# A change to a kernel

A Trainium2 kernel in raw Bass. Each change is traced through the code before it is run; then its result is given, and at the end why.

## The inputs

From the reference program:

~~~python
D_MODEL = 1024
BATCH = 1
SEQ = 256
DEPTH = 2
N_A_LAYERS = DEPTH // 2
N_B_LAYERS = DEPTH - N_A_LAYERS
N_META = 16
EPS = 1e-6
NEG_INF = -1e30
D_FF = 2816
GLA_HEADS = 4
GLA_DK = D_MODEL // 2 // GLA_HEADS
GLA_DV = D_MODEL // GLA_HEADS
GLA_QK = GLA_HEADS * GLA_DK
GLA_V = GLA_HEADS * GLA_DV
GLA_RANK = 16
GLA_TAU = 16.0
GLA_IN = 2 * GLA_QK + 2 * GLA_V + GLA_RANK
CHUNK = 64
N_Q_HEADS = 16
N_KV_HEADS = 4
HEAD_DIM = 64
GROUP = N_Q_HEADS // N_KV_HEADS
WINDOW = 128
ROT_DIM = HEAD_DIM // 4
ROPE_THETA = 500000.0
DEPTH_2 = 1
HG_HEADS = 4
HG_DK = 128
HG_DV = 128
HG_KEY_WIDTH = HG_HEADS * HG_DK
HG_WIDTH = HG_HEADS * HG_DV
HG_CHUNK = 64
MB_HEADS = 8
MB_DH = 64
MB_WIDTH = MB_HEADS * MB_DH
MB_BLOCK = 256
MB_TOPK = 3
MB_QCHUNK = 16
REL_BUCKETS = 32
REL_MAX_DIST = 128
N_GROUPS = 4
EXPERTS_PER_GROUP = 8
N_EXPERTS = N_GROUPS * EXPERTS_PER_GROUP
TOP_K = 2
EXPERT_HIDDEN = 512
MOE_BLOCK = 128
DN_ALPHA = (2.0 * DEPTH_2) ** 0.25
DN_BETA = (8.0 * DEPTH_2) ** -0.25
def setup_inputs(seed=0):
    out = dict(first_inputs(seed))
    for name, value in second_inputs(seed + 1).items():
        if name != "x":
            out[name + "_2"] = value
    return out
def setup_inputs(seed=0):
    import zlib
    import numpy as np
    out = dict(_drawn_inputs(seed))
    spreads = {}
    factors = {'gla_norm': 2.706,
     'kv_norm': 3.182,
     'swa_sinks': 8.0,
     'b_in_2': 8.0,
     'lb_logits_2': 7.995,
     'hg_norm_g_2': 3.565,
     'rel_bias_2': 3.22,
     'b_group_2': 38.335,
     'b_expert_2': 24.197,
     'ln2_b_2': 2.809}
    for name, (base, spread) in spreads.items():
        noise = np.random.default_rng([zlib.crc32(name.encode()), seed]).standard_normal(out[name].shape)
        drawn = base * np.exp(spread * noise) if base else spread * noise
        out[name] = __import__('jax').numpy.asarray(drawn.astype(out[name].dtype))
    for name, factor in factors.items():
        out[name] = (out[name] * factor).astype(out[name].dtype)
    return out
~~~

## The kernel

This version passes the check below. Parts that the changes do not touch are left out, as marked.

~~~python
from contextlib import ExitStack
import numpy as np
import concourse.bass as bass
from concourse import mybir
F32 = mybir.dt.float32
F32R = mybir.dt.float32r
I32 = mybir.dt.int32
U32 = mybir.dt.uint32
ALU = mybir.AluOpType
ACT = mybir.ActivationFunctionType
AX = mybir.AxisListType.X
P = 128
D = 1024
KT = D // P
SEQ = 256
META = 16
TA = SEQ + META
FF = 2816
FT = FF // P
EPS = 1e-6
# ... lines 21 to 23 left out
NEG = -1e30
# ... lines 25 to 29 left out
RAW = 2
PARTS = 4
UNIT = 2 * KT * P
OUT_UNIT = FT * P
HALF = OUT_UNIT // 2
# ... lines 35 to 48 left out
def constants():
# ... lines 50 to 54 left out
    part = np.where(d < 8, i + 8, i - 8)
# ... lines 56 to 71 left out
    own = np.where(t <= s, 0, NEG)
# ... lines 73 to 89 left out
class Stream:
    def __init__(self):
        self.n = 0
    def take(self, n):
        first, self.n = self.n, self.n + n
        return first
class Tiles:
    def __init__(self, uses, banks, n):
        self.banks, self.base = banks, {b: uses[b] for b in banks}
        for i in range(n):
            uses[banks[i % len(banks)]] += 1
    def at(self, i, it=0, body=0):
        b = self.banks[i % len(self.banks)]
        return b, self.base[b] + i // len(self.banks) + it * (body // len(self.banks))
def two_blocks(nc, xT, w_units, w_out_units, w_gate_up, w_down, table, levels, params, rows, out):
    ctx = ExitStack()
    with ctx:
        def sb(name, shape, dt=F32):
            return ctx.enter_context(nc.sbuf_tensor(name, shape, dt))
        def sem(name):
            return ctx.enter_context(nc.semaphore(name))
# ... lines 111 to 113 left out
        zg = sb("zg", [P, KT * TA])
        sq = sb("sq", [P, 2, TA])
        acc = sb("acc", [P, TA])
        var = sb("var", [P, TA])
        std = sb("std", [P, TA])
        rs = sb("rs", [P, TA])
        kT = sb("kT", [P, 2, TA])
        vs = sb("vs", [P, 3, 256])
        small = sb("small", [P, 320])
        cst = sb("cst", [P, NC_COLS])
        par = sb("par", [P, NP_COLS])
        halfg = sb("halfg", [P, 96])
# ... lines 126 to 128 left out
        with before_moe as early:
            def eb(name, shape, dt=F32):
                return early.enter_context(nc.sbuf_tensor(name, shape, dt))
            raw = eb("raw", [P, RAW * OUT_UNIT])
            w_hi = eb("w_hi", [P, PARTS * HALF], F32R)
            w_lo = eb("w_lo", [P, PARTS * HALF], F32R)
            with ExitStack() as ffn_only:
                hid_hi = ffn_only.enter_context(nc.sbuf_tensor("hid_hi", [P, FT * TA], F32R))
                hid_lo = ffn_only.enter_context(nc.sbuf_tensor("hid_lo", [P, FT * TA], F32R))
# ... lines 138 to 141 left out
        ps = [ctx.enter_context(nc.psum_tensor(f"ps{b}", [P, 512], F32)) for b in range(8)]
        bias_rows = nc.dram_tensor("bias_rows", [8, P * 384], F32, kind="Internal").ap()
        def C(name, a=0, b=None, parts=slice(0, P)):
            at, n = C_COLS[name]
            return cst[parts, at + a:at + (n if b is None else b)]
# ... lines 147 to 158 left out
        def tile(buf, m, t, w=TA):
            return buf[:, m * w:m * w + t]
# ... lines 161 to 228 left out
        consts_in, params_in, x_in, levels_in, rows_in, ln2_in = (
            sem(n) for n in ("consts_in", "params_in", "x_in", "levels_in", "rows_in", "ln2_in"))
        bias_out, bias_in, out_stored = sem("bias_out"), sem("bias_in"), sem("out_stored")
        full = [sem(f"full{b}") for b in range(8)]
        evac = [sem(f"evac{b}") for b in range(8)]
        landed = [sem(f"landed{s}") for s in range(RAW)]
        hi_made, lo_made, hw_made = sem("hi_made"), sem("lo_made"), sem("hw_made")
        e_landed = [sem(f"e_landed{s}") for s in range(2 * EXP_UNITS)]
        half_begun = sem("half_begun")
        exp_begun = sem("exp_begun")
# ... lines 239 to 244 stand in the diff
        act_chain, dve_chain = sem("act_chain"), sem("dve_chain")
        soft_made, decay_in, decay_made = (sem(n) for n in ("soft_made", "decay_in", "decay_made"))
        q_roped, neg_max, exp_made, p_ready = (sem(n) for n in ("q_roped", "neg_max", "exp_made", "p_ready"))
        lb_in, lb_exp = sem("lb_in"), sem("lb_exp")
        hg_arg, hg_ln, lvl_in, lvl_exp, lvl_ready = (
            sem(n) for n in ("hg_arg", "hg_ln", "lvl_in", "lvl_exp", "lvl_ready"))
        ln_in, centred, ln_squared, x2_ready = (sem(n) for n in ("ln_in", "centred", "ln_squared", "x2_ready"))
        route_in, route_exp, m_ready, table_ready = (
            sem(n) for n in ("route_in", "route_exp", "m_ready", "table_ready"))
        p_made, pw_made, pw_turned, parts_made, moved = (
            sem(n) for n in ("p_made", "pw_made", "pw_turned", "parts_made", "moved"))
        y_zeroed, silu_made, y_done = (sem(n) for n in ("y_zeroed", "silu_made", "y_done"))
        fin_centred, fin_squared, fin_var, fin_std, out_ready = (
# ... lines 258 to 263 stand in the diff
            plan[f"out{n}"] = (units.take(KT), Tiles(uses, MAIN, KT))
        def tiles(name, banks, n):
            plan[name] = Tiles(uses, banks, n)
        tiles("stat0", [7], 1)
        tiles("bias", [4, 5, 6], 8)
# ... lines 269 to 282 left out
        plan["gout"] = (units.take(4), Tiles(uses, MAIN, 8))
        tiles("stat3", [7], 1)
        tiles("stat4", [7], 1)
        ffn_plan(1)
        tiles("stat5", [7], 1)
# ... lines 288 to 294 stand in the diff
        plan["sq"] = (units.take(4), Tiles(uses, MAIN, 8))
        tiles("qrot", [4, 5], 8)
        tiles("ss", MAIN, 32)
# ... lines 298 to 324 left out
        N_UNITS = units.n
# ... lines 326 to 330 left out
        for key, val in plan.items():
# ... lines 332 to 334 left out
            first = val[0]
# ... lines 336 to 347 left out
        for kind, _, first, n in runs:
            for u in range(first, first + n):
                is_out[u] = bool(kind)
        def half_size(u):
            return HALF if is_out[u] else UNIT // 2
        def raw_slot(u, a, n):
            return raw[:, (u % RAW) * OUT_UNIT + a:(u % RAW) * OUT_UNIT + a + n]
        def part(w, c, a, n):
            return w[:, (c % PARTS) * HALF + a:(c % PARTS) * HALF + a + n]
        @block.sync
        def _(sp):
            sp.dma_start(h[:, :], xT).then_inc(x_in, 16)
            sp.dma_start(par[:, :], params).then_inc(params_in, 16)
            def load(kind, row, u, it=0):
                n = OUT_UNIT if kind else UNIT
                src = (w_out_units if kind else w_units)[bass.ds(row + RAW * it, 1), :, :]
# ... lines 364 to 366 left out
            for kind, row, first, n in runs:
# ... lines 368 to 372 left out
                row, first, n = row + head, first + head, n - head
# ... lines 374 to 378 left out
            def load_expert(e, slot, wait=None):
                for i in range(EXP_UNITS):
                    if wait is not None:
                        sp.wait_ge(exp_begun, wait + i)
                    if i < 4:
                        src = w_gate_up[bass.ds(e, 1), 2 * P * i:2 * P * (i + 1), :]
                    else:
                        src = w_down[bass.ds(e, 1), 2 * P * (i - 4):2 * P * (i - 3), :]
                    at = slot * EXP_UNITS + i
                    sp.dma_start(ring[:, at * UNIT:(at + 1) * UNIT].rearrange("p (k n) -> p k n", k=2),
                                 src.rearrange("a (k p) n -> p (a k) n", p=P)).then_inc(e_landed[at], 16)
# ... lines 390 to 400 left out
        def _(pool):
            for i in (5, 6, 7):
                pool.wait_ge(evac[plan["bias"].at(i)[0]], plan["bias"].at(i)[1] + 1)
# ... lines 404 to 409 left out
            for i in range(8):
                src = bias_rows[i, 127:127 + P * 383].rearrange("(p n) -> p n", p=P)[:, 0:SEQ]
                pool.dma_start(b_bias[:, i * SEQ:(i + 1) * SEQ], src).then_inc(bias_in, 16)
# ... lines 413 to 419 left out
        def _(pe):
            def mm(out_ap, lhsT, rhs, start, stop):
                return nc.tensor.matmul(out_ap, lhsT, rhs, start=start, stop=stop, skip_group_check=True)
# ... lines 423 to 425 left out
            def free(t):
                if not isinstance(t[1], int) or t[1] > 0:
                    pe.wait_ge(evac[t[0]], t[1])
                return ps[t[0]]
            def taken(t):
                pe.wait_ge(evac[t[0]], t[1] + 1)
            def arrive(u, j, it=0):
                c = 2 * u + j
                pe.wait_ge(lo_made, c + 1 + 2 * RAW * it)
                return c
            def three(out_ap, hi, lo, moving_hi, moving_lo, start, stop):
# ... lines 437 to 443 stand in the diff
                        c = arrive(u, j // (n_tiles // 2), it)
                    bank = free(t)
                    for k in range(kt):
                        a = (j % (n_tiles // 2) * kt + k) * P
                        x = slice((at + k) * TA, (at + k) * TA + w)
                        if x_base is not None and j == 0:
                            pe.wait_ge(x_ready, x_base + k + 1)
                        first, m = three(bank[:, 0:w], part(w_hi, c, a, P), part(w_lo, c, a, P),
                                         src[0][:, x], src[1][:, x], k == 0, k == kt - 1)
# ... lines 453 to 459 stand in the diff
                    for k in range(KT):
                        if k % 4 == 0:
                            c = arrive(u, k // 4)
                        x = slice(k * TA + a, k * TA + a + n)
                        first, m = three(bank[0:n, 0:256], src[0][:, x], src[1][:, x],
                                         part(w_hi, c, k % 4 * 256, 256), part(w_lo, c, k % 4 * 256, 256),
                                         k == 0, k == KT - 1)
# ... lines 467 to 513 stand in the diff
                stat(0, TA)
                for i in range(8):
                    t = plan["bias"].at(i)
                    bank = free(t)
# ... lines 518 to 534 stand in the diff
                bank = free(t)
                mm(bank[:, 0:TA], W("w_gate", i * GDK, (i + 1) * GDK, slice(0, RANK)), g_lr[0:RANK, :],
                   True, True).then_inc(full[t[0]], 1)
# ... lines 538 to 554 left out
            for i in range(GH):
# ... lines 556 to 559 left out
                turn(bank[0:META, 256:384], g_kw[:, i * TA + SEQ:(i + 1) * TA]).then_inc(full[t[0]], 1)
# ... lines 561 to 587 left out
            for i in range(GH):
                taken(plan["o"].at(2 * i + 1))
                t = plan["gst"].at(i)
                bank = free(t)
                mm(bank[:, 0:TA], C("ones"), tile(g_sq, 2 * i, TA), True, False)
# ... lines 593 to 614 stand in the diff
                    taken(plan["sq"][1].at(i))
                    t = plan["qrot"].at(i)
# ... lines 617 to 626 stand in the diff
                S, TT, V = (plan[x] for x in names)
                def scores(g):
                    done(g)
# ... lines 630 to 650 left out
                for g in range(groups):
                    if g + 1 < groups:
                        scores(g + 1)
                    for u in range(4):
# ... lines 655 to 657 left out
                        pe.wait_ge(p_ready, first + 4 * g + u + 1)
# ... lines 659 to 668 left out
            attend(("ss", "sT", "sv"), 8, 0, a_p, TA, a_pT,
                   lambda g, hs, n: s_q[hs, g * SEQ + n * P:g * SEQ + (n + 1) * P],
                   lambda g, hs, key, size: kT[hs, g // 4, key:key + size],
                   lambda g, b, key, size: vs[0:size, key // P, (2 * (g // 4) + b) * 64:(2 * (g // 4) + b) * 64 + 64],
                   lambda n: swa_segs[n],
# ... lines 674 to 683 stand in the diff
                if LEVELS[n]:
                    pe.wait_ge(lvl_ready, n + 1)
                for p in range(2):
# ... lines 687 to 730 left out
            for i in range(4):
# ... lines 732 to 734 left out
                mm(bank[:, 0:SEQ], C("ones"), b_sq[:, i * SEQ:(i + 1) * SEQ], True, True).then_inc(full[t[0]], 1)
# ... lines 736 to 859 left out
        def _(act):
            chain, ahead = [0], [0]
            def did(ins):
                ins.then_inc(act_chain, 1)
                chain[0] += 1
            def own():
                act.wait_ge(act_chain, chain[0])
# ... lines 867 to 887 stand in the diff
            def operands(n, w, gain_of, also=None):
                for m in range(KT):
                    if n:
                        act.wait_ge(h_ready, 8 * (n // 2 - 1) + m + 1)
                    if also is not None:
                        high(m, tile(h, m, w), w, hid_hi, scale=also(m))
# ... lines 894 to 899 stand in the diff
            def root(t, src, dst):
                act.wait_ge(evac[t[0]], t[1] + 1)
# ... lines 902 to 921 stand in the diff
                    tg = T.at(2 * j, it, 4)
                    act.wait_ge(evac[tg[0]], tg[1] + 1)
                    nc.scalar.activation(tile(sg, j, w), tile(sg, j, w), ACT.Silu).then_inc(gate_silu, 1)
                with act.Fori(0, FT // 2 - 1) as it:
# ... lines 926 to 937 stand in the diff
            split_to(plan["in0"][0] + 1)
            act.wait_ge(lb_in, 2)
            nc.scalar.activation(small[:, 0:8], small[:, 0:8], ACT.Exp).then_inc(lb_exp, 1)
# ... lines 941 to 961 left out
            nc.scalar.activation(g_e2, g_e1, ACT.Ln, bias=C("ones", 0, 1)).then_inc(soft_made, 1)
            act.wait_ge(decay_in, 1)
            nc.scalar.activation(g_e0, g_b, ACT.Exp, scale=1.0 / 16).then_inc(decay_made, 1)
            nc.scalar.activation(g_e1, g_b, ACT.Exp, scale=-1.0 / 16).then_inc(decay_made, 1)
            act.wait_ge(decay_in, 2)
            nc.scalar.activation(g_e2, g_e2, ACT.Exp, scale=1.0 / 16).then_inc(decay_made, 1)
# ... lines 968 to 1054 left out
            for i in range(4):
# ... lines 1056 to 1059 left out
                nc.scalar.activation(b_kf[:, i * SEQ:(i + 1) * SEQ], bank[:, 0:SEQ], ACT.Sigmoid, scale=-1.0,
                                     bias=small[:, 12 + i:13 + i]).then_inc(evac[t[0]], 1)
# ... lines 1062 to 1079 left out
            for i in range(4):
# ... lines 1081 to 1083 left out
                nc.scalar.activation(b_a[:, i * SEQ:(i + 1) * SEQ], bank[:, 0:SEQ], ACT.Copy).then_inc(evac[t[0]], 1)
# ... lines 1085 to 1088 left out
            h3 = h[:, :].rearrange("p (m t) -> p m t", m=KT)[:, :, 0:SEQ]
            z3 = zg[:, :].rearrange("p (m t) -> p m t", m=KT)[:, :, 0:SEQ]
            act.wait_ge(centred, 1)
            nc.scalar.activation(z3, h3, ACT.Square).then_inc(ln_squared, 1)
            root(plan["lnvar"].at(0), var[:, 0:SEQ], std[:, 0:SEQ])
            for i in range(4):
                t = plan["xtok"].at(i)
                nc.scalar.activation(m_x[:, (i // 2) * D + (i % 2) * 512:(i // 2) * D + (i % 2) * 512 + 512],
                                     filled(t)[:, :], ACT.Copy).then_inc(evac[t[0]], 1)
# ... lines 1098 to 1104 left out
            nc.scalar.activation(m_xT, filled(t)[:, :], ACT.Copy).then_inc(evac[4], 1)
            with act.Fori(0, n_pairs) as pair:
                for s in range(2):
# ... lines 1108 to 1110 left out
                    nc.scalar.activation(m_sg, ps[5][:, 0:256], ACT.Silu).then_inc(silu_made, 1)
                    act.wait_ge(full[6], E_BASE[6] + b + 1)
                    nc.scalar.activation(m_hT, ps[6][:, 0:256], ACT.Copy).then_inc(ht_made, 1)
                    nc.scalar.activation(m_pT, ps[6][:, 256:512], ACT.Copy).then_inc(evac[6], 1)
                    act.wait_ge(full[4], E_BASE[4] + b + 1)
                    nc.scalar.activation(m_xT, ps[4][:, :], ACT.Copy).then_inc(evac[4], 1)
# ... lines 1117 to 1121 left out
            nc.scalar.activation(small[:, 104:106], small[:, 102:104], ACT.Sqrt).then_inc(fin_std, 1)
            for p in range(2):
                act.wait_ge(out_ready, p + 1)
                act.dma_start(out[0, p * P:(p + 1) * P, :], m_o[:, p * D:(p + 1) * D]).then_inc(out_stored, 16)
# ... lines 1126 to 1132 stand in the diff
                chain[0] += 1
                return chain[0]
            def own(c=None):
                dve.wait_ge(dve_chain, chain[0] if c is None else c)
            def then(ins):
                did(ins)
                own()
            def filled(t):
                dve.wait_ge(full[t[0]], t[1] + 1)
# ... lines 1142 to 1157 stand in the diff
            def to_x(m, src, w):
                dst = tile(x_hi, m, w), tile(x_lo, m, w)
                then(v.tensor_copy(dst[0], src))
                low_part(dst, src).then_inc(x_ready, 1)
            def add_square(n, m, w):
                q = 8 * (n // 2) + m
                dve.wait_ge(sq_made, q + 1)
# ... lines 1165 to 1171 stand in the diff
                v.tensor_scalar(mid, bank[:, 0:w], 1.0 / mean_of, eps, ALU.mult, ALU.add).then_inc(evac[t[0]], 1)
                stds[0] += 1
# ... lines 1174 to 1180 stand in the diff
                src = tile(h, m, w) if src is None else src
                hi = tile(dst[0], m, w).bitcast(F32)
                if factor is None:
                    e = v.tensor_tensor(tile(dst[1], m, w), src, hi, ALU.subtract)
                else:
                    e = v.scalar_tensor_tensor(tile(dst[1], m, w), src, factor, hi, ALU.mult, ALU.subtract)
                e.then_inc(x_ready, 1)
# ... lines 1188 to 1221 stand in the diff
                    tg, tu = T.at(2 * j, it, 4), T.at(2 * j + 1, it, 4)
                    at = it * (2 * TA) + j * TA
                    cols = slice(at, at + w) if isinstance(it, int) else bass.ds(at, w)
                    g, x = tile(sg, j, w), tile(hw, j, w)
                    dve.wait_ge(full[tg[0]], tg[1] + 1)
                    v.tensor_tensor(g, ps[tg[0]][:, 0:w], rs[:, 0:w], ALU.mult).then_inc(evac[tg[0]], 1)
                    dve.wait_ge(full[tu[0]], tu[1] + 1)
                    v.tensor_tensor(x, ps[tu[0]][:, 0:w], rs[:, 0:w], ALU.mult).then_inc(evac[tu[0]], 1)
                    mine(tu)
                    dve.wait_ge(gate_silu, FT * n + 2 * it + j + 1)
                    v.tensor_tensor(hid_hi[:, cols], x, g, ALU.mult)
# ... lines 1233 to 1246 stand in the diff
            did(v.tensor_tensor(small[:, 0:4], l0, small[:, 8:12], ALU.subtract))
            v.tensor_tensor(small[:, 4:8], l1, small[:, 8:12], ALU.subtract).then_inc(lb_in, 1)
            v.tensor_scalar(halfg[:, :], W("gains"), 0.5, None, ALU.mult).then_inc(lb_in, 1)
# ... lines 1250 to 1256 stand in the diff
            sum_squares(TA)
            split_to(plan["in0"][0] + 1)
            inverse_rms(0, TA)
# ... lines 1260 to 1271 left out
            for i in range(8):
                t = plan["r"][1].at(i)
                split_to(plan["r"][0] + i // 2 + 1)
                v.tensor_tensor(tile(g_r, i, TA), filled(t)[:, 0:TA], rs[:, :], ALU.mult).then_inc(evac[t[0]], 1)
                if i == 1:
# ... lines 1277 to 1282 stand in the diff
                        v.tensor_scalar(tile(g_b, n, TA), filled(t)[:, 0:TA], W("b_gate", n, n + 1), None, ALU.add)\
                            .then_inc(evac[t[0]], 1)
            mine(plan["gate"].at(3))
# ... lines 1286 to 1298 left out
            v.tensor_tensor(e4[:, :, SEQ:TA], b4[:, :, TA - 1:TA].to_broadcast([P, GH, META]), b4[:, :, SEQ:TA],
                            ALU.subtract).then_inc(decay_in, 1)
# ... lines 1301 to 1359 left out
            for i in range(GH):
                r = tile(g_kw, i, TA)
                stds[0] += 1
                dve.wait_ge(std_made, stds[0])
# ... lines 1364 to 1381 left out
            for i in range(2):
                t = plan["ks"][1].at(i)
                v.tensor_tensor(tile(s_kraw, i, TA), filled(t)[:, 0:TA], rs[:, :], ALU.mult).then_inc(evac[t[0]], 1)
            split_to(plan["in2"][0])
            for i in range(2):
                t = plan["krot"].at(i)
                bank = filled(t)
                v.tensor_tensor(tile(s_krot, i, TA), bank[:, 0:TA], C("sin"), ALU.mult).then_inc(evac[t[0]], 1)
# ... lines 1390 to 1399 left out
            def rotate(i):
# ... lines 1401 to 1406 left out
                v.tensor_tensor(x, bank[:, 0:SEQ], C("sin", 0, SEQ), ALU.mult).then_inc(evac[t[0]], 1)
# ... lines 1408 to 1410 left out
            for j in range(4):
                split_to(plan["sq"][0] + j + 1)
                for i in (2 * j, 2 * j + 1):
# ... lines 1414 to 1419 stand in the diff
            rotate(6)
            rotate(7)
            def attend(names, groups, first, pb, pitch, widths, mask_of, sinks, between=None):
# ... lines 1423 to 1444 left out
                for g in range(groups):
# ... lines 1446 to 1448 left out
                    dve.wait_ge(exp_made, first + g + 1)
# ... lines 1450 to 1469 left out
            for i in range(8):
                last = v.tensor_tensor(b_bias[:, i * SEQ:(i + 1) * SEQ], b_bias[:, i * SEQ:(i + 1) * SEQ], C("ninf"), ALU.add)
# ... lines 1472 to 1497 left out
            for n in range(8):
# ... lines 1499 to 1504 left out
                if n < 7:
                    last = v.tensor_tensor(d3[:, :, 1, :], b3[:, :, 1, :], ref, ALU.subtract)
                else:
                    last = v.tensor_copy(d3[:, :, 1, :], b3[:, :, 1, :])
# ... lines 1509 to 1578 left out
            h3 = h[:, :].rearrange("p (m t) -> p m t", m=KT)[:, :, 0:SEQ]
# ... lines 1580 to 1823 left out
~~~

## The check

Each version is built for the chip and then run in the instruction-level simulator with its race detector on. The run must end, and the outputs must be finite and agree with the reference within bounds. A version can fail by a data race, a semaphore race, a deadlock, NaN or inf, wrong values, a read of memory that it has not written, or a refusal by the build. The simulator fills memory that was never written with NaN and refuses most reads of bytes that still belong to an earlier tile.

## Change 1, to the kernel above

~~~diff
--- before.py
+++ after.py
@@ -239,6 +239,7 @@
         ht_made, w_taken, yhi_made = sem("ht_made"), sem("w_taken"), sem("yhi_made")
         sq_made, sq_used, std_made = sem("sq_made"), sem("sq_used"), sem("std_made")
         squared, sums_made = sem("squared"), sem("sums_made")
+        eps_set, eps_made, turned_back = sem("eps_set"), sem("eps_made"), sem("turned_back")
         xhi_made, scaled = sem("xhi_made"), sem("scaled")
         gate_silu, hid_made = sem("gate_silu"), sem("hid_made")
         x_ready, h_ready = sem("x_ready"), sem("h_ready")
@@ -258,6 +259,7 @@
             sem(n) for n in ("fin_centred", "fin_squared", "fin_var", "fin_std", "out_ready"))
         units, uses = Stream(), [0] * 8
         MAIN = [0, 1, 2, 3]
+        G_INDEX = {0: 0, 1: 2, 2: 3, 3: 5}
         plan = {}
         def ffn_plan(n):
             plan[f"in{n}"] = (units.take(FT), Tiles(uses, MAIN, 2 * FT))
@@ -288,7 +290,7 @@
         tiles("stat6", [7], 1)
         plan["ks"] = (units.take(1), Tiles(uses, MAIN, 2))
         tiles("krot", [4, 5], 2)
-        plan["vs"] = (units.take(1), Tiles(uses, MAIN, 3))
+        plan["vs"] = (units.take(1), Tiles(uses, [2, 3, 0], 3))
         ffn_plan(2)
         tiles("stat7", [7], 1)
         tiles("stat8", [7], 1)
@@ -437,7 +439,24 @@
                 first = mm(out_ap, hi, moving_hi, start, False)
                 mm(out_ap, hi, moving_lo, False, False)
                 return first, mm(out_ap, lo, moving_hi, False, stop)
-            def project(u, T, i, src, w, it=0, body=0, kt=KT, n_tiles=2, at=0, x_base=None):
+            def project_as_made(u, T, i, src, w, x_base):
+                ts = [T.at(i), T.at(i + 1)]
+                cs = [arrive(u, j) for j in range(2)]
+                banks = [free(t) for t in ts]
+                for k in range(KT):
+                    x = slice(k * TA, k * TA + w)
+                    pe.wait_ge(x_ready, x_base + k + 1)
+                    for j in range(2):
+                        first, m = three(banks[j][:, 0:w], part(w_hi, cs[j], k * P, P), part(w_lo, cs[j], k * P, P),
+                                         src[0][:, x], src[1][:, x], k == 0, k == KT - 1)
+                        if (k, j) in ((0, 0), (KT - 1, 1)):
+                            first.then_inc(half_begun, 1)
+                        if k == KT - 1:
+                            m.then_inc(full[ts[j][0]], 1)
+            def project(u, T, i, src, w, it=0, body=0, kt=KT, n_tiles=2, at=0, x_base=None, between=None):
+                if x_base is not None and n_tiles == 2:
+                    project_as_made(u, T, i, src, w, x_base)
+                    return
                 for j in range(n_tiles):
                     t = T.at(i + j, it, body)
                     if j % (n_tiles // 2) == 0:
@@ -453,7 +472,9 @@
                         if j % (n_tiles // 2) == 0 and k == 0:
                             first.then_inc(half_begun, 1)
                     m.then_inc(full[t[0]], 1)
-            def project_tokens(u, T, i, src, spans):
+                    if j == 0 and between is not None:
+                        between()
+            def project_tokens(u, T, i, src, spans, between=None):
                 for j, (a, n) in enumerate(spans):
                     t = T.at(i + j)
                     bank = free(t)
@@ -467,47 +488,58 @@
                         if (j, k) in ((0, 0), (len(spans) - 1, 4)):
                             first.then_inc(half_begun, 1)
                     m.then_inc(full[t[0]], 1)
+                    if j == 0 and between is not None:
+                        between()
+            def stat_begin(n, w):
+                t = plan[f"stat{n}"].at(0)
+                bank = free(t)
+                pe.wait_ge(sq_used, 7 * (n // 2 + 1))
+                mm(bank[:, 0:w], C("ones"), acc[:, 0:w], True, False)
+            def stat_end(n, w):
+                t = plan[f"stat{n}"].at(0)
+                pe.wait_ge(sq_made, 8 * (n // 2 + 1))
+                mm(ps[t[0]][:, 0:w], C("ones"), sq[:, 1, 0:w], False, True).then_inc(full[t[0]], 1)
             def stat(n, w, columns=False):
                 t = plan[f"stat{n}"].at(0)
-                if n % 2:
-                    pe.wait_ge(sq_used, 8 * (n // 2 + 1))
-                else:
-                    pe.wait_ge(sums_made, n // 2 + 1)
+                pe.wait_ge(sums_made, n // 2 + 1)
                 bank = free(t)
-                m = mm(bank[:, 0:w], C("ones"), acc[:, 0:w], True, True)
+                for i in range(2):
+                    m = mm(bank[:, 0:w], C("ones"), tile(zg, i, w), i == 0, i == 1)
                 if columns:
                     for s, (a, size) in enumerate(((0, P), (P, P), (SEQ, META))):
-                        m = mm(bank[0:size, 300 + s:301 + s], acc[:, a:a + size], C("ones", 0, 1), True, True)
+                        for i in range(2):
+                            m = mm(bank[0:size, 300 + s:301 + s], zg[:, i * TA + a:i * TA + a + size],
+                                   C("ones", 0, 1), i == 0, i == 1)
                 m.then_inc(full[t[0]], 1)
             X, HID = (x_hi, x_lo), (hid_hi, hid_lo)
             def ffn(n, x_base, w, between=None):
                 u0, T = plan[f"in{n}"]
                 project(u0, T, 0, X, w, x_base=x_base)
-                if between is not None:
-                    between()
-                project(u0 + 1, T, 2, X, w)
+                project(u0 + 1, T, 2, X, w, between=between)
                 with pe.Fori(1, FT // RAW) as it:
                     for j in range(RAW):
                         project(u0 + j, T, 2 * j, X, w, it, 2 * RAW)
                 u1, T = plan[f"out{n}"]
-                with pe.Fori(0, KT // 4) as it2:
-                    for j in range(4):
-                        t = T.at(j, it2, 4)
-                        bank = free(t)
-                        if j == 0:
-                            pe.wait_ge(hid_made, FT * (n + 1) - 1)
-                        for k in range(FT):
-                            if j == 0 and k == FT - 1:
-                                pe.wait_ge(hid_made, FT * (n + 1))
-                            if k % (FT // 2) == 0:
-                                c = arrive(u1 + j, k // (FT // 2), 2 * it2)
-                            a = k % (FT // 2) * P
-                            x = slice(k * TA, k * TA + w)
-                            first, m = three(bank[:, 0:w], part(w_hi, c, a, P), part(w_lo, c, a, P),
-                                             hid_hi[:, x], hid_lo[:, x], k == 0, k == FT - 1)
-                            if k % (FT // 2) == 0:
-                                first.then_inc(half_begun, 1)
-                        m.then_inc(full[t[0]], 1)
+                for j in range(KT):
+                    t = T.at(j)
+                    bank = free(t)
+                    if j == 0:
+                        pe.wait_ge(hid_made, FT * (n + 1) - 1)
+                    for k in range(FT):
+                        if j == 0 and k == FT - 1:
+                            pe.wait_ge(hid_made, FT * (n + 1))
+                        if j == KT - 1 and k == FT // 2 - 1:
+                            stat_begin(2 * G_INDEX[n] + 1, w)
+                        if k % (FT // 2) == 0:
+                            c = arrive(u1 + j, k // (FT // 2))
+                        a = k % (FT // 2) * P
+                        x = slice(k * TA, k * TA + w)
+                        first, m = three(bank[:, 0:w], part(w_hi, c, a, P), part(w_lo, c, a, P),
+                                         hid_hi[:, x], hid_lo[:, x], k == 0, k == FT - 1)
+                        if k % (FT // 2) == 0:
+                            first.then_inc(half_begun, 1)
+                    m.then_inc(full[t[0]], 1)
+                stat_end(2 * G_INDEX[n] + 1, w)
             def first_stat():
                 pe.wait_ge(consts_in, 16)
                 pe.wait_ge(params_in, 16)
@@ -518,17 +550,15 @@
                     mm(bank[:, 0:384], W("rel_bias", i, i + 1, slice(0, 32)).to_broadcast([32, P]),
                        C("onehot", 0, 384, slice(0, 32)), True, True).then_inc(full[t[0]], 1)
             ffn(0, 0, TA, first_stat)
-            stat(1, TA)
             u0, T = plan["r"]
             project(u0, T, 0, X, TA, x_base=8)
-            stat(2, TA, True)
             t = plan["lr"].at(0)
             bank = free(t)
             for k in range(KT):
                 m = mm(bank[0:RANK, 0:TA], W("w_lr", k * RANK, (k + 1) * RANK), h[:, k * TA:(k + 1) * TA],
                        k == 0, k == KT - 1)
             m.then_inc(full[t[0]], 1)
-            project(u0 + 1, T, 2, X, TA)
+            project(u0 + 1, T, 2, X, TA, between=lambda: stat(2, TA, True))
             taken(plan["lr"].at(0))
             for i in range(GH):
                 t = plan["gate"].at(i)
@@ -593,22 +623,20 @@
                 mm(bank[:, 0:TA], C("ones"), tile(g_sq, 2 * i + 1, TA), False, True).then_inc(full[t[0]], 1)
             u0, T = plan["gout"]
             for j in range(4):
-                project(u0 + j, T, 2 * j, X, TA, x_base=None if j else 16)
-            stat(3, TA)
+                project(u0 + j, T, 2 * j, X, TA, x_base=None if j else 16,
+                        between=(lambda: stat_begin(3, TA)) if j == 3 else None)
+            stat_end(3, TA)
             ffn(1, 24, TA, lambda: stat(4, TA))
-            stat(5, TA)
             u0, T = plan["ks"]
             project(u0, T, 0, HID, TA, x_base=32)
-            stat(6, TA, True)
             u0, T = plan["vs"]
-            project_tokens(u0, T, 0, HID, ((0, P), (P, P), (SEQ, META)))
+            project_tokens(u0, T, 0, HID, ((0, P), (P, P), (SEQ, META)), lambda: stat(6, TA, True))
             for i in range(2):
                 taken(plan["ks"][1].at(i))
                 t = plan["krot"].at(i)
                 bank = free(t)
                 mm(bank[:, 0:TA], C("rot"), tile(s_kraw, i, TA), True, True).then_inc(full[t[0]], 1)
             ffn(2, 40, SEQ)
-            stat(7, SEQ)
             u0, T = plan["sq"]
             def rotate(j):
                 for i in (2 * j, 2 * j + 1):
@@ -617,10 +645,9 @@
                     bank = free(t)
                     mm(bank[:, 0:SEQ], C("rot"), s_q[:, i * SEQ:(i + 1) * SEQ], True, True).then_inc(full[t[0]], 1)
             for j in range(4):
-                project(u0 + j, T, 2 * j, X, SEQ, x_base=None if j else 48)
-                if j == 0:
-                    stat(8, SEQ)
-                else:
+                project(u0 + j, T, 2 * j, X, SEQ, x_base=None if j else 48,
+                        between=(lambda: stat(8, SEQ)) if j == 1 else None)
+                if j:
                     rotate(j - 1)
             rotate(3)
             def attend(names, groups, first, pb, pitch, pT, q_of, k_of, v_of, segs, done, lag=0):
@@ -674,10 +701,10 @@
                    lambda g: pe.wait_ge(q_roped, g + 1), lag=1)
             u0, T = plan["sout"]
             for j in range(4):
-                project(u0 + j, T, 2 * j, X, SEQ, x_base=None if j else 56)
-            stat(9, SEQ)
+                project(u0 + j, T, 2 * j, X, SEQ, x_base=None if j else 56,
+                        between=(lambda: stat_begin(9, SEQ)) if j == 3 else None)
+            stat_end(9, SEQ)
             ffn(3, 64, SEQ, lambda: stat(10, SEQ))
-            stat(11, SEQ)
             def level(n):
                 if n == 0:
                     taken(plan["hq"][1].at(3))
@@ -867,21 +894,23 @@
             def filled(t):
                 act.wait_ge(full[t[0]], t[1] + 1)
                 return ps[t[0]]
+            def split_half(u, j, it=0, filled_since=False):
+                n = half_size(u)
+                c = 2 * u + j
+                act.wait_ge(landed[u % RAW], 16 * (u // RAW + 1) + 16 * it)
+                if (not isinstance(it, int) or c >= PARTS) and not filled_since:
+                    act.wait_ge(half_begun, c - PARTS + 2 + 2 * RAW * it)
+                nc.scalar.activation(part(w_hi, c, 0, n), raw_slot(u, j * n, n), ACT.Copy).then_inc(hi_made, 1)
             def split(u, it=0):
-                n = half_size(u)
-                act.wait_ge(landed[u % RAW], 16 * (u // RAW + 1) + 16 * it)
-                for j in range(2):
-                    c = 2 * u + j
-                    if not isinstance(it, int) or c >= PARTS:
-                        act.wait_ge(half_begun, c - PARTS + 2 + 2 * RAW * it)
-                    nc.scalar.activation(part(w_hi, c, 0, n), raw_slot(u, j * n, n), ACT.Copy).then_inc(hi_made, 1)
-            def split_to(u):
-                while ahead[0] <= min(u, N_UNITS - 1):
-                    split(ahead[0])
+                split_half(u, 0, it)
+                split_half(u, 1, it)
+            def split_to(u, halves=2):
+                while ahead[0] < min(2 * u + halves, 2 * N_UNITS):
+                    split_half(ahead[0] // 2, ahead[0] % 2)
                     ahead[0] += 1
             def square(q, src, w):
-                if q >= 2:
-                    act.wait_ge(sq_used, q - 1)
+                if q % 8 >= 2:
+                    act.wait_ge(sq_used, 7 * (q // 8) + q % 8 - 1)
                 nc.scalar.activation(sq[:, q % 2, 0:w], src, ACT.Square).then_inc(sq_made, 1)
             def high(m, src, w, dst=x_hi, **scale):
                 nc.scalar.activation(tile(dst, m, w), src, ACT.Copy, **scale).then_inc(xhi_made, 1)
@@ -894,6 +923,9 @@
                     else:
                         high(m, tile(h, m, w), w, scale=gain_of(m))
                     nc.scalar.activation(tile(zg, m, w), tile(h, m, w), ACT.Square).then_inc(squared, 1)
+                if n:
+                    nc.scalar.activation(sq[:, 0, 0:w], var[:, 0:w], ACT.Square,
+                                         scale=float((EPS * D / P) ** 0.5)).then_inc(eps_made, 1)
                 if also is not None:
                     for m in range(KT):
                         high(m, tile(h, m, w), w, scale=gain_of(m))
@@ -902,20 +934,34 @@
                 nc.scalar.activation(dst, src, ACT.Sqrt).then_inc(std_made, 1)
             def root_stat(n, w, columns=False):
                 t = plan[f"stat{n}"].at(0)
+                bank = filled(t)
+                if n == 0:
+                    act.wait_ge(eps_set, 1)
                 if columns:
-                    act.wait_ge(evac[t[0]], t[1] + 1)
-                    nc.scalar.activation(small[:, 252:255], small[:, 248:251], ACT.Sqrt)
-                root(t, var[:, 0:w], std[:, 0:w])
+                    nc.scalar.activation(small[:, 252:254], bank[:, 300:302], ACT.Sqrt, scale=1.0 / D)
+                    nc.scalar.activation(small[0:META, 254:255], bank[0:META, 302:303], ACT.Sqrt, scale=1.0 / D)
+                if n % 2 or n == 0:
+                    nc.scalar.activation((var if n else std)[:, 0:w], bank[:, 0:w], ACT.Sqrt, bias=small[:, 264:265],
+                                         scale=1.0 / D).then_inc(evac[t[0]], 1)
+                else:
+                    nc.scalar.activation(std[:, 0:w], bank[:, 0:w], ACT.Sqrt, scale=1.0 / D).then_inc(evac[t[0]], 1)
             def branch_out(name, n, g, table, w, per=2):
                 u0, T = plan[name]
+                nc.scalar.preload_act_table(ACT.Sqrt)
                 for m in range(KT):
                     split_to(u0 + m // per + 1)
+                    if m == KT - 1:
+                        split_to(u0 + m // per + 2, 1)
                     t = T.at(m)
                     bank = filled(t)
                     square(8 * (n // 2) + m, bank[:, 0:w], w)
                     nc.scalar.activation(tile(zg, m, w), bank[:, 0:w], ACT.Copy,
                                          scale=gain(g, m, table)).then_inc(evac[t[0]], 1)
                 root_stat(n, w)
+                u = u0 + (KT - 1) // per + 2
+                if u < N_UNITS:
+                    split_half(u, 1, filled_since=True)
+                    ahead[0] += 1
             def ffn(n, g, w):
                 u0, T = plan[f"in{n}"]
                 def gate(j, it):
@@ -926,12 +972,11 @@
                     for j in range(2):
                         gate(j, it)
                         split(u0 + j + 2, it)
-                ahead[0] = u0 + FT
+                ahead[0] = 2 * (u0 + FT)
                 for j in range(2):
                     gate(j, FT // 2 - 1)
                     split_to(u0 + FT + j)
-                branch_out(f"out{n}", 2 * g_index[n] + 1, g, halfg, w, 1)
-            g_index = {0: 0, 1: 2, 2: 3, 3: 5}
+                branch_out(f"out{n}", 2 * G_INDEX[n] + 1, g, halfg, w, 1)
             act.wait_ge(params_in, 16)
             act.wait_ge(x_in, 16)
             operands(0, TA, lambda m: gain(0, m))
@@ -1126,7 +1171,7 @@
             act.wait_ge(out_stored, 32)
         @block.vector
         def _(dve):
-            chain, ahead, stds, highs, sums = [0], [0], [0], [0], [0]
+            chain, ahead, stds, highs, sums, turns = [0], [0], [0], [0], [0], [0]
             v = nc.vector
             def did(ins):
                 ins.then_inc(dve_chain, 1)
@@ -1142,16 +1187,18 @@
                 return ps[t[0]]
             def mine(t):
                 dve.wait_ge(evac[t[0]], t[1] + 1)
+            def split_half(u, j, it=0):
+                n = half_size(u)
+                c = 2 * u + j
+                dve.wait_ge(hi_made, c + 1 + 2 * RAW * it)
+                v.tensor_tensor(part(w_lo, c, 0, n), raw_slot(u, j * n, n), part(w_hi, c, 0, n).bitcast(F32),
+                                ALU.subtract).then_inc(lo_made, 1)
             def split(u, it=0):
-                n = half_size(u)
-                for j in range(2):
-                    c = 2 * u + j
-                    dve.wait_ge(hi_made, c + 1 + 2 * RAW * it)
-                    v.tensor_tensor(part(w_lo, c, 0, n), raw_slot(u, j * n, n), part(w_hi, c, 0, n).bitcast(F32),
-                                    ALU.subtract).then_inc(lo_made, 1)
-            def split_to(u):
-                while ahead[0] <= min(u, N_UNITS - 1):
-                    split(ahead[0])
+                split_half(u, 0, it)
+                split_half(u, 1, it)
+            def split_to(u, halves=2):
+                while ahead[0] < min(2 * u + halves, 2 * N_UNITS):
+                    split_half(ahead[0] // 2, ahead[0] % 2)
                     ahead[0] += 1
             def low_part(dst, src):
                 return v.tensor_tensor(dst[1], src, dst[0].bitcast(F32), ALU.subtract)
@@ -1165,7 +1212,7 @@
                 if m == 0:
                     v.tensor_copy(acc[:, 0:w], sq[:, q % 2, 0:w]).then_inc(sq_used, 1)
                 else:
-                    dve.wait_ge(sq_used, q)
+                    dve.wait_ge(sq_used, 7 * (n // 2) + m)
                     v.tensor_tensor(acc[:, 0:w], acc[:, 0:w], sq[:, q % 2, 0:w], ALU.add).then_inc(sq_used, 1)
             def inverse_root(t, w, mean_of, eps, mid, root, dst):
                 bank = filled(t)
@@ -1174,7 +1221,15 @@
                 dve.wait_ge(std_made, stds[0])
                 then(v.reciprocal(dst, root))
             def inverse_rms(n, w):
-                inverse_root(plan[f"stat{n}"].at(0), w, D, EPS, var[:, 0:w], std[:, 0:w], rs[:, 0:w])
+                mine(plan[f"stat{n}"].at(0))
+                then(v.reciprocal(rs[:, 0:w], (var if n % 2 else std)[:, 0:w]))
+            def turn_back(w):
+                own()
+                then(v.reciprocal(acc[:, 0:w], var[:, 0:w]))
+                h3 = h[:, :].rearrange("p (m t) -> p m t", m=KT)[:, :, 0:w]
+                q = acc[:, 0:w].rearrange("p (a t) -> p a t", a=1).to_broadcast([P, KT, w])
+                v.tensor_tensor(h3, h3, q, ALU.mult).then_inc(turned_back, 1)
+                turns[0] += 1
             def low(m, w, factor=None, dst=(x_hi, x_lo), src=None):
                 highs[0] += 1
                 dve.wait_ge(xhi_made, highs[0])
@@ -1188,34 +1243,45 @@
             def sum_squares(w):
                 sums[0] += 1
                 dve.wait_ge(squared, 8 * sums[0])
-                squares = zg[:, :].rearrange("p (m t) -> p t m", m=KT)[:, 0:w, :]
-                v.tensor_reduce(acc[:, 0:w], squares, AX, ALU.add).then_inc(sums_made, 1)
+                z4 = zg[:, :].rearrange("p (m t) -> p m t", m=KT)
+                then(v.tensor_tensor(z4[:, 0:4, 0:w], z4[:, 0:4, 0:w], z4[:, 4:8, 0:w], ALU.add))
+                last = v.tensor_tensor(z4[:, 0:2, 0:w], z4[:, 0:2, 0:w], z4[:, 2:4, 0:w], ALU.add)
+                if sums[0] > 1:
+                    then(last)
+                    dve.wait_ge(eps_made, sums[0] - 1)
+                    last = v.tensor_tensor(tile(zg, 0, w), tile(zg, 0, w), sq[:, 0, 0:w], ALU.add)
+                last.then_inc(sums_made, 1)
             def inverse_rms_columns(n, w):
-                t = plan[f"stat{n}"].at(0)
-                bank = filled(t)
-                v.tensor_scalar(small[:, 248:250], bank[:, 300:302], 1.0 / D, EPS, ALU.mult, ALU.add)
-                v.tensor_scalar(small[0:META, 250:251], bank[0:META, 302:303], 1.0 / D, EPS, ALU.mult, ALU.add)
                 inverse_rms(n, w)
                 then(v.reciprocal(small[:, 256:259], small[:, 252:255]))
             def residual(name, n, w, factor_of=None, dst=(x_hi, x_lo), per=2):
                 u0, T = plan[name]
                 for m in range(KT):
                     split_to(u0 + m // per + 1)
-                    add_square(n, m, w)
-                inverse_rms(n, w)
+                    if m < KT - 1:
+                        add_square(n, m, w)
+                split_to(u0 + (KT - 1) // per + 2, 1)
+                if n == 11:
+                    inverse_rms(n, w)
+                else:
+                    mine(plan[f"stat{n}"].at(0))
                 for m in range(KT):
                     mine(T.at(m))
                 steps = []
                 for m in range(KT + 2):
                     if m < KT:
-                        z = tile(zg, m, w)
-                        steps.append(did(v.tensor_tensor(z, z, rs[:, 0:w], ALU.mult)))
+                        if n == 11:
+                            e = v.tensor_tensor(tile(zg, m, w), tile(zg, m, w), rs[:, 0:w], ALU.mult)
+                        else:
+                            e = v.tensor_tensor(tile(h, m, w), tile(h, m, w), var[:, 0:w], ALU.mult)
+                        steps.append(did(e))
                     if 1 <= m <= KT:
                         own(steps[m - 1])
                         v.tensor_tensor(tile(h, m - 1, w), tile(h, m - 1, w), tile(zg, m - 1, w), ALU.add)\
                             .then_inc(h_ready, 1)
                     if m >= 2:
                         low(m - 2, w, factor_of and factor_of(m - 2), dst)
+                split_to(u0 + (KT - 1) // per + 2)
             def ffn_in(n, w):
                 u0, T = plan[f"in{n}"]
                 def hidden(j, it):
@@ -1233,14 +1299,21 @@
                     v.tensor_tensor(x, x, g, ALU.mult).then_inc(hw_made, 1)
                     dve.wait_ge(hw_made, FT * n + 2 * it + j + 1)
                     low_part((hid_hi[:, cols], hid_lo[:, cols]), x).then_inc(hid_made, 1)
-                with dve.Fori(0, FT // 2 - 1) as it:
+                for j in range(2):
+                    hidden(j, 0)
+                    split(u0 + j + 2)
+                if n:
+                    turn_back(w)
+                with dve.Fori(1, FT // 2 - 1) as it:
                     for j in range(2):
                         hidden(j, it)
                         split(u0 + j + 2, it)
-                ahead[0] = u0 + FT
+                ahead[0] = 2 * (u0 + FT)
                 for j in range(2):
                     hidden(j, FT // 2 - 1)
                     split_to(u0 + FT + j)
+            did(v.memset(small[:, 252:255], 1.0))
+            v.memset(small[:, 264:265], EPS).then_inc(eps_set, 1)
             dve.wait_ge(params_in, 16)
             l0, l1 = W("lb_logits", 0, 4), W("lb_logits", 4, 8)
             then(v.tensor_tensor(small[:, 8:12], l0, l1, ALU.max))
@@ -1250,7 +1323,6 @@
             then(v.tensor_scalar(small[:, 12:16], W("b_in", 4, 8), -1.0, None, ALU.mult))
             lr3, gn3 = (x.rearrange("p (k n) -> p k n", k=KT) for x in (W("w_lr"), W("gains", 2 * KT, 3 * KT)))
             did(v.tensor_tensor(lr3, lr3, gn3.to_broadcast([P, KT, RANK]), ALU.mult))
-            did(v.memset(small[:, 248:251], 1.0))
             dve.wait_ge(x_in, 16)
             for m in range(KT):
                 low(m, TA, gain(0, m))
@@ -1277,6 +1349,8 @@
                     t = plan["lr"].at(0)
                     v.tensor_tensor(g_lr[0:RANK, :], filled(t)[0:RANK, 0:TA], rs[0:RANK, :], ALU.mult)\
                         .then_inc(evac[t[0]], 1)
+                if i == 2:
+                    turn_back(TA)
                 if i == 3:
                     for n in range(GH):
                         t = plan["gate"].at(n)
@@ -1414,6 +1488,8 @@
                     t = plan["sq"][1].at(i)
                     v.tensor_tensor(s_q[:, i * SEQ:(i + 1) * SEQ], filled(t)[:, 0:SEQ], rs[:, 0:SEQ], ALU.mult)\
                         .then_inc(evac[t[0]], 1)
+                if j == 1:
+                    turn_back(SEQ)
                 if j:
                     rotate(2 * j - 2)
                     rotate(2 * j - 1)
~~~

### Trace

1. Hunks in order.
 - Semaphores `eps_set`, `eps_made`, `turned_back` are added, and `g_index` becomes the shared `G_INDEX`.
 - `vs` moves to banks [2, 3, 0].
 - PE gains `project_as_made` and the `between` hooks. `stat_begin`/`stat_end` split the odd statistics in bank 7. Even statistics read `zg` tiles 0 and 1. The out-projection loop is unrolled to 8 trips.
 - ACT and DVE count `ahead` in halves, and `split_half` may skip `half_begun`.
 - `sq_used` gets 7 increments per phase. ACT writes an eps term into `sq[:,0]`.
 - `root_stat` reads bank 7 directly, raises `evac[7]`, and writes `var` (odd) or `std` (even, 0).
 - DVE: `inverse_rms` is a reciprocal, residual multiplies `h` by `var`, and `turn_back` divides it out through `acc`.
 - DVE: `sum_squares` folds in place, the first `ffn_in` trip is peeled, and `small` columns 252:255 and 264 are memset.

2. Algebra. With r = `var` = sqrt(mean + EPS), residual makes h' = r·h + z, that is r times the true sum. Even statistics need EPS·r². `scale=(EPS * D / P) ** 0.5` gives EPS·D/P·r² per partition. The ones-matmul sums 128 partitions to EPS·D·r², and `scale=1.0 / D` leaves EPS·r². So `rs` = 1/(r·std) cancels r in X and HID. The column statistics read the same `zg` and carry the same term. Statistic 0 uses the bias at column 264. Statistic 11 takes the old form, `zg * rs`.

3. Is `h` turned back once per scaled phase? Statistic 1: `r` at i == 2. 3: `ffn_in(1)`. 5: `ffn_in(2)`. 7: `sq` at j == 1. 9: `ffn_in(3)`. `ffn_in(0)` is excluded by `if n:`. After statistic 5 only SEQ columns are restored, but later residuals use SEQ. Closed.

4. Nothing printed waits on `turned_back`, and `turns` is never read. Does the next residual read `h` unordered? After `turn_back`, `hidden` raises `hw_made` and DVE waits on it: `dve.wait_ge(hw_made, FT * n + 2 * it + j + 1)`. In the other phases `add_square` waits on its own `sq_used`. The Trainium skill (PSUM page) calls the VectorE queue strict FIFO, and an own completion observed from a later instruction covers the earlier multiply. Closed by those waits. Inside `turn_back`, `then(v.reciprocal(...))` orders `acc`.

5. Who still reads `h` when it is turned? `lr` on PE reads it, but DVE at i == 1 waited `filled(t)` for `lr`. ACT's reads are covered by `squared` 8·sums and by `xhi_made` in `low`. For phase 5 the second `high` pass feeds X, and `hidden(0)` waits on a full bank computed from X.

6. `sq` and `acc`. q = 2: wait 1, add 0 done. q = 7: wait 6, add 5 done. Next phase q = 10: 7 + 2 − 1 = 8, add 0 of that phase. `add_square` m waits 7·phase + m, matching. q = 8 and 9 have no wait: slot 1 was read by `stat_end` and slot 0 by the eps add. ACT has since passed `filled` for the odd and the even statistic, the latter behind `sums_made`. The eps write to slot 0 follows DVE's add 6, since `stat_begin` waited for 7 and ACT waited for `full[7]`.

7. Bank 7. `stat_begin` starts with True and `stat_end` accumulates with False. Between them PE writes only MAIN banks, so the has_written bits stay set, as the PSUM page of the Trainium skill describes. In `columns`, each pair finishes before the next `start` clears bits, and data stays. ACT reads the columns first and then the wide row that raises `evac[7]`. In FIFO order that release covers both reads.

8. Could `stat_begin` deadlock in the out projection? At j = 7, k = 10 it needs `sq_used` 7, hence ACT's square 6 and DVE's add 6. Both precede their m = 7 splits. ACT at m = 6 splits to u0+7, whose second half needs `half_begun` 2u0+13, already raised. At m = 7 the half c = 2u0+18 needs 2u0+16, raised at k = 11, after `stat_begin` is satisfied. For `gout`, tile 6 has raised `full` before the hook. Half 2u0+10 needs 2u0+8, raised by tile 7's first matmul. No cycle.

9. `filled_since=True` skips a wait for c = 2(u0+9)+1. The buffer's former half is 2(u0+7)+1, the last one of the projection. `stat_end` comes after all its matmuls, and ACT waited for that matmul's `full` in `root_stat`. MATMULs complete in order. With per = 2 it is 2(u0+5)+1 against 2(u0+3)+1, also the last. `ahead` goes from odd to even, as DVE's closing `split_to` also leaves it.

10. `project_as_made` raises `half_begun` at (0,0) and at (7,1). The second comes after chunk 0's last use at (7,0), so count c1+1 frees c0. Unit u+1's second half needs 2u+1, given by (0,0). Unit u+2's first half needs 2u+2, given by (7,1). Its two arrivals are split before: after an FFN output, for example, residual splits both halves of the next unit at m = 7.

11. Delayed statistics. In `r`, tile 2 needs unit 1, split at the end of residual before DVE waits for statistic 2. In `vs`, j = 0 uses bank 2 and then issues statistic 6. Only j = 2 needs bank 0, released by the `ks` evacuation that statistic 6 allows. `ffn` tile 2 and `sq` tile 2 take bank 2, free from the previous projection. The `vs` list has three banks and three tiles, so each gets one use.

12. `zg`: the DVE folds are ordered by `then`. PE reads tiles 0 and 1 after `sums_made`, and ACT rewrites `zg` only after `filled` of that statistic. `tile(zg, i, w)` has pitch TA, matching `z4`.

13. `var` is rewritten by ACT at the next odd statistic. That `full[7]` stands behind `sq_used` from DVE instructions after `turn_back`'s read. `std_made` loses the root_stat increments and `stds` the matching counts, while `root` and `inverse_root` remain paired. `evac[7]` gets one increment per statistic, from ACT instead of DVE.

14. Initialisation: `small[:, 252:255]` is memset on all rows, so rows 16 and up of column 254 are 1 for the reciprocal. Column 264 is signalled by `eps_set` before the first use. Any other user of these columns, or of `zg`, would stand in left-out lines. `preload_act_table` is not defined in the printed lines, so its acceptance rests with the builder.

15. The peeled `hidden(j, 0)` plus Fori 1..9 plus the final trip 10 covers 11 trips. The unrolled out loop's arrivals equal the former ones: 2·RAW·2 = 8 halves per four units.

16. No fault was followed to a failure. The riskiest new access is the next residual's read of `h` after `turn_back`, closed by DVE's waits on its own later `hw_made` and `sq_used`. Next is the skipped `half_begun`, closed by `filled` on the statistic after `stat_end`. The forecast is a pass, with leftover risk in unseen lines and in the table preload.

Verdict before the run: it passes the check (chance of passing: 80 in 100).

### Result

The version passed the check. It also gave the right result on a Trainium2 chip.

## Why change 1 passed

A near version deadlocked:

~~~text
DeadlockException: Deadlock detected!
simulate(): machine quiescent with 53 timeline(s) still parked — deadlock:
  core 0 I-12347: parked on SemWait { wait: SyncWait { sync_type: semaphore, id: 128, ant_name: Some("lo_made"), wait_mode: sem_ge_reg, wait_value: None, wait_reg: Some("SP_tmp_136") }, receive_overhead_ns: 0 }
  core 0 I-1331: parked on SemWait { wait: SyncWait { sync_type: semaphore, id: 159, ant_name: Some("x_ready"), wait_mode: sem_ge_imm, wait_value: Some(9), wait_reg: None }, receive_overhead_ns: 29 }
~~~

From that version to this one:

~~~diff
--- before.py
+++ after.py
@@ -291,5 +291,5 @@
         plan["ks"] = (units.take(1), Tiles(uses, MAIN, 2))
         tiles("krot", [4, 5], 2)
-        plan["vs"] = (units.take(1), Tiles(uses, MAIN, 3))
+        plan["vs"] = (units.take(1), Tiles(uses, [2, 3, 0], 3))
         ffn_plan(2)
         tiles("stat7", [7], 1)
@@ -895,9 +895,9 @@
                 act.wait_ge(full[t[0]], t[1] + 1)
                 return ps[t[0]]
-            def split_half(u, j, it=0):
+            def split_half(u, j, it=0, filled_since=False):
                 n = half_size(u)
                 c = 2 * u + j
                 act.wait_ge(landed[u % RAW], 16 * (u // RAW + 1) + 16 * it)
-                if not isinstance(it, int) or c >= PARTS:
+                if (not isinstance(it, int) or c >= PARTS) and not filled_since:
                     act.wait_ge(half_begun, c - PARTS + 2 + 2 * RAW * it)
                 nc.scalar.activation(part(w_hi, c, 0, n), raw_slot(u, j * n, n), ACT.Copy).then_inc(hi_made, 1)
@@ -959,5 +959,8 @@
                                          scale=gain(g, m, table)).then_inc(evac[t[0]], 1)
                 root_stat(n, w)
-                split_to(u0 + (KT - 1) // per + 2)
+                u = u0 + (KT - 1) // per + 2
+                if u < N_UNITS:
+                    split_half(u, 1, filled_since=True)
+                    ahead[0] += 1
             def ffn(n, g, w):
                 u0, T = plan[f"in{n}"]
~~~

The tightest place is the odd half that ACT splits at the end of `branch_out`. After an FFN output it is c = 2u0+19, and its ordinary wait asks `half_begun` for c − PARTS + 2 = 2u0+17. The output projection's sixteen halves bring the count only to 2u0+16; the next count comes from the first matmul of the following projection.

In the near version ACT took that wait before `operands`. The following projection waits on `x_ready`, DVE's `low` waits on `xhi_made`, and for the projection `r` ACT makes that only in `operands`. The parked `x_ready` value 9 is `x_base=8` plus k + 1 at k = 0, the first step of `project(u0, T, 0, X, TA, x_base=8)`. The `lo_made` entry, waiting on `SP_tmp_136`, is likely the loader stuck behind it.

`split_half(u, 1, filled_since=True)` drops the wait. Reuse stays safe because `root_stat` has passed `filled` for the matmul in `stat_end`, issued after the last reader of that buffer; the TensorE skill page has matmuls complete in order.

A second cycle, not run: with `MAIN`, the first `vs` tile would need bank 0 from `ks`, whose evacuation needs statistic 6, issued only after that tile. `Tiles(uses, [2, 3, 0], 3)` avoids it. The rules come from the code.

The trace in hindsight. The forecast was right. Step 9 decided it: former halves 2u0+15 (per = 1) and 2u0+7 (per = 2) recount correctly. It showed the skipped wait safe but did not say that keeping it would deadlock. Step 10's "Unit u+1's second half needs 2u+1, given by (0,0)" is wrong for a projection that follows `branch_out`: that half is the one split with `filled_since=True` and has no such wait, and keeping the wait there is the near version's deadlock. Step 11 closed the `vs` bank order.

Step 8 is false in "needs `half_begun` 2u0+13, already raised": ACT has then passed only `filled` of tile 5, and 2u0+13 is raised by tile 6's first matmul, which may still be pending. It does come, since unit u0+6 was split at m = 5 and bank 2 was released at m = 2.

Step 14 rested on left-out lines and on the builder for `preload_act_table`. The pass settles acceptance of that call and shows no conflict over the new `small` columns in this run.

To carry over. When a prefetch is moved ahead of the work that feeds the next projection, compare its wait with the last count the current projection can raise; if it is one more, find another signal that already covers the buffer's last reader. When a statistic is moved behind a tile, check that this tile's bank is not freed only by that statistic.
